# A change to a kernel

A Trainium2 kernel in raw Bass. Each change is traced through the code before it is run; then its result is given, and at the end why.

## The inputs

From the reference program:

~~~python
D_MODEL = 1024
BATCH = 1
SEQ = 256
DEPTH = 1
N_MEM = 256
SB_HEADS = 8
SB_HEAD_DIM = 64
SB_WIDTH = SB_HEADS * SB_HEAD_DIM
ML_HEADS = 4
ML_HEAD_DIM = 128
ML_WIDTH = ML_HEADS * ML_HEAD_DIM
ML_CONV = 4
ML_CHUNK = 128
XA_HEADS = 4
XA_HEAD_DIM = 128
XA_WIDTH = XA_HEADS * XA_HEAD_DIM
N_BRANCH = 3
D_FF = 2816
FF_CONV = 3
Q_BLOCK = 128
EPS = 1e-6
IN_SIZES = (SB_WIDTH, SB_WIDTH, SB_WIDTH, ML_WIDTH, ML_WIDTH, ML_WIDTH, ML_WIDTH,
            ML_HEADS, ML_HEADS, XA_WIDTH, N_BRANCH * D_MODEL)
IN_TOTAL = sum(IN_SIZES)
DEPTH_2 = 2
MEM_LEN = 256
HG_HEADS = 8
HG_KDIM = 128
HG_VDIM = 128
HG_QK_W = HG_HEADS * HG_KDIM
HG_WIDTH = HG_HEADS * HG_VDIM
HG_CHUNK = 64
MLA_HEADS = 8
MLA_NOPE = 64
MLA_ROPE = 32
MLA_VDIM = 64
MLA_WIDTH = MLA_HEADS * MLA_VDIM
MLA_Q_RANK = 256
MLA_KV_RANK = 128
ROPE_THETA = 10000.0
MEM_HEADS = 4
MEM_HDIM = 128
MEM_WIDTH = MEM_HEADS * MEM_HDIM
MIX_WIDTH = HG_WIDTH + MLA_WIDTH + MEM_WIDTH
IN_WIDTH = sum(IN_SIZES_2)
RMS_EPS = 1e-6
def setup_inputs(seed=0):
    out = dict(first_inputs(seed))
    for name, value in second_inputs(seed + 1).items():
        if name != "x":
            out[name + "_2"] = value
    return out
def setup_inputs(seed=0):
    import zlib
    import numpy as np
    out = dict(_drawn_inputs(seed))
    spreads = {}
    factors = {'g_mix': 3.499,
     'ml_conv_b': 8.0,
     'ml_b_i': 64.0,
     'ml_g_out': 8.0,
     'g_mem': 8.0,
     'xa_g_q': 8.0,
     'xa_g_k': 8.0,
     'g_ffn': 3.784,
     'ff_conv_b': 7.596,
     'mem_2': 6.149,
     'hgrn_lb_logits_2': 4.042,
     'hgrn_out_norm_2': 8.0,
     'mla_q_norm_2': 8.0,
     'mla_kv_norm_2': 8.0,
     'w_mla_uq_2': 4.52,
     'w_mla_uk_2': 5.019,
     'w_mla_uv_2': 2.892,
     'w_mem_k_2': 6.875,
     'w_mem_v_2': 5.94}
    for name, (base, spread) in spreads.items():
        noise = np.random.default_rng([zlib.crc32(name.encode()), seed]).standard_normal(out[name].shape)
        drawn = base * np.exp(spread * noise) if base else spread * noise
        out[name] = __import__('jax').numpy.asarray(drawn.astype(out[name].dtype))
    for name, factor in factors.items():
        out[name] = (out[name] * factor).astype(out[name].dtype)
    return out
~~~

## The kernel

This version passes the check below. Parts that the changes do not touch are left out, as marked.

~~~python
import contextlib
import math
import numpy as np
import concourse.bass as bass
from concourse import mybir
F32 = mybir.dt.float32
F32R = mybir.dt.float32r
U32 = mybir.dt.uint32
I32 = mybir.dt.int32
ALU = mybir.AluOpType
ACT = mybir.ActivationFunctionType
AX = mybir.AxisListType
P = 128
SEQ, DM = 256, 1024
NB = SEQ // P
KT = DM // P
# ... lines 17 to 23 left out
FT = D_FF // P
HG_H, HG_D = 8, 128
# ... lines 26 to 28 left out
TRI = P + P + P
HALVES = (64, 32, 16, 8, 4, 2, 1)
SMALL = HALVES[2:]
def constants():
# ... lines 33 to 56 left out
    at, n = {}, 0
    for name, a in parts.items():
        at[name] = (n, n + a.shape[1])
# ... lines 60 to 69 left out
    return np.ascontiguousarray(table), at, np.ascontiguousarray(tree.reshape(P, -1))
# ... lines 71 to 75 left out
PARAM_NAMES = {"block1": ("g_mix", "g_mem", "g_ffn", "ml_conv_w", "ml_conv_b"), "ffn": ("ff_conv_w", "ff_conv_b"),
               "heads": ("xa_g_q", "xa_g_k", "hgrn_out_norm_2", "mla_q_norm_2", "mla_kv_norm_2"), "logits": ("hgrn_lb_logits_2",)}
PARAMS = {"block1": 0, "ffn": 8 * KT, "heads": 8 * KT + 8 * FT, "logits": 8 * KT + 8 * FT + 10,
# ... lines 79 to 96 left out
def block1_groups(a):
    w = a["w_in"][0]
    o = {}
    at = 0
    for name, n in (("sbq", 512), ("sbk", 512), ("sbv", 512), ("mlq", 512), ("mlk", 512), ("mlv", 512),
                    ("mlo", 512), ("if", 8), ("xaq", 512), ("gate", 3 * DM)):
        o[name] = at
        at += n
# ... lines 105 to 122 left out
def layer_groups(a, L):
    w = a["w_in_2"][L]
    o = {}
    at = 0
    for name, n in (("hgq", DM), ("hgf", DM), ("hgi", DM), ("hgg", DM), ("ckv", Q_RANK + KV_RANK + ROPE),
                    ("mlag", 512), ("memq", 512), ("memg", 512)):
        o[name] = at
        at += n
# ... lines 131 to 140 left out
    at = [name for name, _ in groups].index("hgg0")
    groups[at:] = [("mlaout0", mlaout[0]), ("hgo0", []), ("hgg0", hg["hgg0"]), ("hgo1", []), ("hgg1", hg["hgg1"]), ("hgo2", []),
                   ("mlaout1", mlaout[1])]
# ... lines 144 to 151 left out
class Signals:
    def __init__(self, new):
# ... lines 154 to 252 left out
        self.mla_yh = new("mla_yh")
        self.mla_yl = new("mla_yl")
        self.hg_l = new("hg_l")
        self.hg_n = new("hg_n")
        self.hg_x = new("hg_x")
        self.hg_u = new("hg_u")
        self.hg_v = new("hg_v")
        self.hg_f = new("hg_f")
        self.hg_lt = new("hg_lt")
        self.hg_lh = new("hg_lh")
        self.hg_ll = new("hg_ll")
        self.hg_d = new("hg_d")
        self.hg_e = new("hg_e")
        self.hg_z = new("hg_z")
# ... lines 267 to 272 stand in the diff
        self.hg_sc = new("hg_sc")
        self.hg_yl = new("hg_yl")
        self.hg_sq = new("hg_sq")
        self.hg_ss = new("hg_ss")
        self.hg_r = new("hg_r")
        self.hg_y = new("hg_y")
        self.hg_yh = new("hg_yh")
        self.ln_v = new("ln_v")
        self.ln_r = new("ln_r")
        self.ln_s = new("ln_s")
        self.eps_ok = new("eps_ok")
        self.merged = new("merged")
STAGES1, STAGES2 = 6, 5
TURN1 = {"h": (0, 0), "ml": (4, 8), "merged": (6, 12), "ffn": (10, 20), "end": (14, 28)}
TURN2 = {"x": (0, 0), "c": (4, 8), "end": (6, 11)}
UNITS = 8
def stack_kernel(nc, a, out):
    groups = [((None, name), ps) for name, ps in block1_groups(a)]
    for L in range(LAYERS):
# ... lines 292 to 295 left out
    for key, ps in groups:
# ... lines 297 to 299 left out
        elif key[1] == "memq":
            runs = [((key[0], name), b, b + 2) for b in (0, 2) for name in ("memq", "memg")]
        elif key[1] == "hgi1":
            runs = [(key, 0, 3), ((key[0], "mlaout0"), 0, 2), (key, 3, 4)]
        elif key[1] in ("hgout1", "memg", "mlaout0"):
# ... lines 305 to 315 left out
    with ctx:
# ... lines 317 to 323 left out
        y_hi = sb("y_hi", [P, FT, SEQ], F32R)
        y_lo = sb("y_lo", [P, FT, SEQ], F32R)
# ... lines 326 to 333 left out
        stat = sb("stat", [P, 256])
# ... lines 335 to 339 left out
        mix = ctx.enter_context(nc.psum_tensor("mix", [P, 4, 512], F32))
# ... lines 341 to 344 left out
        cols2 = par[:, PARAMS["ffn"]:PARAMS["heads"]].rearrange("p (v k) -> p v k", k=2 * FT)
        cols3 = par[:, PARAMS["heads"]:PARAMS["logits"]]
# ... lines 347 to 352 left out
        def ar(at, *dims):
            v = arena[:, at:at + math.prod(dims)]
# ... lines 355 to 371 left out
            def link(ins):
                count[0] += 1
                ins.then_inc(sem, 1)
                eng.wait_ge(sem, count[0])
# ... lines 376 to 381 left out
        def bank(name, L=None):
            return proj[place[L, name] % 2][:, :, :]
        def tiles(name, L=None):
            return bank(name, L).rearrange("p b (j t) -> p (b j) t", t=SEQ)
        def stage(n, L):
            return s.mixed, n if L is None else STAGES1 + STAGES2 * L + n
# ... lines 388 to 421 left out
        AT, AC = ar(0, HG_H, TRI), ar(3072, 16, 32)
        HZ = [ar(4096 + n * 2048, 4, 2, SEQ) for n in range(2)]
        HQT, HKT, HV, HGT = ar(14336, 8, SEQ), ar(10240, 8, SEQ), ar(12288, NB, DM), ar(8192, 8, SEQ)
        LNG, LNB = ar(12288, DM), ar(13312, DM)
        LF_hi = y_hi[:, 0:8, :].rearrange("p k t -> p (k t)").rearrange("p (b d) -> p b d", b=NB)
        LF_lo = y_lo[:, 0:8, :].rearrange("p k t -> p (k t)").rearrange("p (b d) -> p b d", b=NB)
        C_hi, C_lo = y_hi[:, 8:11, :], y_lo[:, 8:11, :]
        MEM_hi, MEM_lo = y_hi[:, 14:22, :], y_lo[:, 14:22, :]
        TREE_IN = ar(12288, 2048)
        def halves(mul, u, i):
            l = 4 * (u % 2) + i
            half = P if l == 0 else HALVES[l - 1]
            heads = slice(u // 2 * 2, u // 2 * 2 + 2)
            z = HZ[u % 2][:, i, :, :].rearrange("p h t -> p (h t)").rearrange("p (n s x) -> p n s x", s=2, x=half)
            k, q = HKT[:, heads, :], HQT[:, heads, :]
            kq = bass.AP(tensor=k.tensor, offset=k.offset, ap=[k.ap[0], [2 * half, SEQ // half], [q.offset - k.offset + half, 2], [1, half]])
            return mul(z, z, kq, ALU.mult)
        def pair_of(v, p):
            return v[:, 2 * p:2 * p + 2, :]
        def both(v, b_step, n):
            return bass.AP(tensor=v.tensor, offset=v.offset, ap=[v.ap[0], [TRI, 2], [b_step, 2], [1, n]])
        block = ctx.enter_context(nc.Block())
        @block.sync
        def _(sp):
            for c, loads in enumerate(pieces):
                if c in (0, 2):
                    half = slice(c * KT // 4, c * KT // 4 + KT // 2)
                    sp.dma_start(MEM[:, half, :], a["mem"][:, half, :]).then_inc(s.mem_rest if c else s.mem_in, 16)
# ... lines 450 to 459 left out
            for c in range(2):
                cols = slice(c * 512, (c + 1) * 512)
                sp.wait_ge(s.ln_x, 4 * LAYERS - 1 + c)
                sp.dma_start(out[0, P:SEQ, cols], X[:, 1, cols]).then_inc(s.out_done, 16)
            sp.wait_ge(s.out_done, 48)
        @block.gpsimd
        def _(pool):
            pool.wait_ge(s.w_lo, 4 * SLOTS)
            pool.dma_start(TREE_IN[:, :], a["tree"]).then_inc(s.tree_in, 16)
            pool.dma_start(gout[:, :], a["ml_g_out"].rearrange("l h d -> l (h d)").to_broadcast([P, 512])).then_inc(s.rows_in, 16)
            pool.dma_start(posi[:, :], a["positions"]).then_inc(s.rows_in, 16)
            mem2 = a["mem_2"]
            pool.wait_ge(s.ml_s, 1)
            pool.dma_start(MEM2_AT[None], mem2).then_inc(s.mem2_in, 16)
            for L in range(LAYERS):
                if L + 1 < LAYERS:
                    pool.wait_ge(*(stage(6, None) if L == 0 else stage(STAGES2, L - 1)))
# ... lines 477 to 483 stand in the diff
                pool.dma_start(LNB[:, :], a["ln_b_2"][L:L + 1, :].to_broadcast([P, DM])).then_inc(s.ln_in, 16)
# ... lines 485 to 491 stand in the diff
                    pe.wait_ge(evac[g % 2], g // 2)
                o_feature, o_token = tiles(name, L), bank(name, L)
                total = sum(piece_dims(loads)[0] for loads in ps)
                seen = sum(piece_dims(loads)[0] for loads in ps[:begin_at])
                k0 = tile0 + seen
                for n in range(begin_at, end_at):
                    loads = ps[n]
                    slot = at[n] % SPLIT
                    pe.wait_ge(s.w_lo, at[n] + 1)
                    k, cols = piece_dims(loads)
                    if ready is not None:
                        ready(seen + k)
                    wh = whi[slot][:, 0:k * cols].rearrange("p (k c) -> p k c", c=cols)
                    wl = wlo[slot][:, 0:k * cols].rearrange("p (k c) -> p k c", c=cols)
                    last = None
                    if name.rstrip("0123456789") in FEATURE_MAJOR:
                        rows = min(cols, P)
                        for j in range(cols // rows):
                            o = o_feature[0:rows, j, :]
                            for i in range(k):
                                begin, end = seen + i == 0, seen + i == total - 1
                                wc = slice(j * rows, (j + 1) * rows)
                                mm(o, wh[:, i, wc], hi[:, k0 + i, :], start=begin and j % 2 == 0, stop=False, skip_group_check=True)
                                mm(o, wh[:, i, wc], lo[:, k0 + i, :], start=False, stop=False, skip_group_check=True)
                                last = mm(o, wl[:, i, wc], hi[:, k0 + i, :], start=False, stop=end, skip_group_check=True)
                    else:
                        for b in range(NB):
                            o = o_token[:, b, 0:cols]
                            tb = slice(b * P, (b + 1) * P)
                            for i in range(k):
                                begin, end = seen + i == 0, seen + i == total - 1
                                mm(o, hi[:, k0 + i, tb], wh[:, i, :], start=begin, stop=False)
                                mm(o, hi[:, k0 + i, tb], wl[:, i, :], start=False, stop=False)
# ... lines 525 to 530 stand in the diff
            def project_by_block(name, L, hi, lo, begin_at, half):
                ps, at, o_token = shape[L, name], number[L, name], bank(name, L)
                for b in range(NB):
                    tb = slice(b * P, (b + 1) * P)
                    k0 = sum(piece_dims(loads)[0] for loads in ps[:begin_at])
                    for n in range(begin_at, len(ps)):
                        pe.wait_ge(s.w_lo, at[n] + 1)
                        k, cols = piece_dims(ps[n])
                        wh = whi[at[n] % SPLIT][:, 0:k * cols].rearrange("p (k c) -> p k c", c=cols)
                        wl = wlo[at[n] % SPLIT][:, 0:k * cols].rearrange("p (k c) -> p k c", c=cols)
                        o = o_token[:, b, 0:cols]
                        for i in range(k):
                            end = n == len(ps) - 1 and i == k - 1
                            mm(o, hi[:, k0 + i, tb], wh[:, i, :], start=False, stop=False)
                            mm(o, hi[:, k0 + i, tb], wl[:, i, :], start=False, stop=False)
                            last = mm(o, lo[:, k0 + i, tb], wh[:, i, :], start=False, stop=end)
                        if b == NB - 1:
                            last.then_inc(s.w_used, 1)
                        elif n == len(ps) - 1:
                            last.then_inc(half, 1)
                        k0 += k
            def turn(n, src, tile0=0):
                for k in range(tile0, tile0 + n):
                    for b in range(NB):
                        last = nc.tensor.transpose(mix[:, k // 2, (k % 2) * SEQ + b * P:(k % 2) * SEQ + (b + 1) * P], src(k, b), ident)
                    if k % 2 or k == tile0 + n - 1:
# ... lines 557 to 576 left out
            def values(V, W, heads):
                for hh, h in enumerate(heads):
# ... lines 579 to 582 left out
            project("xak", None, MEM_hi, MEM_lo, ready=lambda k: pe.wait_ge(s.mem_lo, k))
# ... lines 584 to 609 left out
            for grp, more in enumerate((("mlq", "mlk"), ("mlv", "mlo"))):
# ... lines 611 to 615 left out
                for hh in range(4):
                    h = 4 * grp + hh
                    rows = slice(64 * (h % 2), 64 * (h % 2) + 64)
# ... lines 619 to 661 left out
            project("out00", None, y_hi, y_lo, 4)
# ... lines 663 to 668 left out
            project("out01", None, y_hi, y_lo, 4)
# ... lines 670 to 683 left out
            for c in range(2):
                project(f"out2{c}", None, y_hi, y_lo, 0)
            for c in range(2):
                project(f"gate1{c}", None, act_hi, act_lo)
            for c in range(2):
                project(f"out1{c}", None, y_hi, y_lo, 8)
# ... lines 690 to 694 left out
            project("o0", None, act_hi, act_lo, ready=lambda k: pe.wait_ge(s.merged_lo, k))
# ... lines 696 to 700 left out
            project("up0", None, act_hi, act_lo, ready=lambda k: pe.wait_ge(s.ffn_lo, k))
            for c in range(1, FT // 2):
                project(f"up{c}", None, act_hi, act_lo)
            project("down0", None, y_hi, y_lo, ready=lambda k: pe.wait_ge(s.ff_l, (k + 1) // 2))
            project("down1", None, y_hi, y_lo, part=(0, 5))
            def layer(L):
# ... lines 707 to 709 left out
                if L == 0:
                    pe.wait_ge(*out_of("down0", None))
                    turn(KT // 2, lambda k, b: X[:, b, k * P:(k + 1) * P], 0)
                    project("down1", None, y_hi, y_lo, part=(5, 11), half=s.tok_half)
                    project("memq", L, act_hi, act_lo, ready=x_ready, part=(0, 2))
# ... lines 715 to 717 left out
                    project("memq", L, act_hi, act_lo, ready=x_ready, part=(2, 4))
                    project("memg", L, act_hi, act_lo, part=(2, 4))
                else:
# ... lines 721 to 723 left out
                    for part in ((0, 2), (2, 4)):
                        project("memq", L, act_hi, act_lo, ready=x_ready, part=part)
# ... lines 726 to 736 left out
                for c in range(2):
                    project(f"memout{c}", L, y_hi, y_lo)
# ... lines 739 to 786 left out
                def turn_logs(half):
                    for b in range(NB):
                        for j in range(4):
                            last = nc.tensor.transpose(mix[:, 2 + b, j * P:(j + 1) * P], HL[:, 4 * half + j, b * P:(b + 1) * P], ident)
# ... lines 791 to 793 left out
                def decays(u, begin, end):
                    pair, four = u // 2, u % 2
                    if u % 4 == 0 and begin == 0:
                        pe.wait_ge(s.hg_ll, 4 * L + (4 if u else 2))
                    for i in range(begin, end):
                        n, h, b = 4 * u + i, 2 * pair + i // 2, i % 2
                        if n >= 2:
                            pe.wait_ge(s.hg_e, 32 * L + n - 1)
                        o = mix[:, n % 2, :]
                        levels = tree[:, b, 4 * four:4 * four + 4, :].rearrange("p l t -> p (l t)")
                        mm(o, LF_hi[:, b, h * P:(h + 1) * P], levels, start=True, stop=False)
                        mm(o, LF_lo[:, b, h * P:(h + 1) * P], levels, start=False, stop=True).then_inc(s.hg_d, 1)
                pe.wait_ge(s.hg_f, L + 1)
                turn_logs(0)
                pe.wait_ge(s.mla_yl, L + 1)
                project("mlaout0", L, y_hi, y_lo, 8, part=(0, 1))
                pe.wait_ge(s.mla_g, 2 * L + 2)
                decays(0, 0, 2)
                turn_logs(1)
                pe.wait_ge(*stage(4, L))
# ... lines 814 to 849 stand in the diff
                    pe.wait_ge(s.hg_at, 4 * L + p + 1)
                    if p % 2 == 0:
                        pe.wait_ge(*out_of(f"hgi{p // 2}", L))
                    if p < 3:
                        g = place[L, f"hgo{p}"]
                        pe.wait_ge(evac[g % 2], g // 2)
                    for hd in range(2):
                        h = 2 * p + hd
                        o = pair_bank(p)[:, 0, hd * SEQ:(hd + 1) * SEQ]
                        mm(o, HV[:, 0, h * P:(h + 1) * P], AT[:, h, 0:SEQ], start=True, stop=False)
                        last = mm(o[:, P:SEQ], HV[:, 1, h * P:(h + 1) * P], AT[:, h, SEQ:TRI], start=False, stop=True)
                    last.then_inc(s.hg_o, 1)
                def squares(p):
                    pe.wait_ge(s.hg_sq, 4 * L + p + 1)
                    mm(pair_bank(p)[:, 1, :], ones, pair_of(HKT, p), start=True, stop=True).then_inc(s.hg_ss, 1)
                def y_ready(k):
# ... lines 866 to 871 stand in the diff
                        gates(4)
                    elif u < 7:
                        gates(u + 1)
                    else:
                        project("mlaout1", L, y_hi, y_lo, 8, part=(0, 1))
                    decays(u, 2, 4)
                    if u == 4:
# ... lines 879 to 894 stand in the diff
                squares(3)
                project("hgout0", L, y_hi, y_lo, ready=y_ready, part=(1, 3))
                project("hgout1", L, y_hi, y_lo, part=(0, 1))
                project("hgout0", L, y_hi, y_lo, ready=y_ready, part=(3, 4))
                if L + 1 < LAYERS:
                    project("hgout1", L, y_hi, y_lo, part=(1, 4), half=s.tok_half)
                else:
                    project_by_block("hgout1", L, y_hi, y_lo, 1, s.tok_half)
                if L + 1 < LAYERS:
                    pe.wait_ge(s.mem2_ok, L + 2)
                    project("memk", L, MEM_hi, MEM_lo)
            pe.wait_ge(s.tree_ok, 1)
            for L in range(LAYERS):
                layer(L)
        @block.scalar
        def _(act):
# ... lines 911 to 941 left out
            def turned(what, L, n, dst, scale, at=0):
                banks, _ = TURN1[what] if L is None else TURN2[what]
                if L is not None:
                    banks += TURN1["end"][0] + TURN2["end"][0] * L
                for k in range(at, at + n):
# ... lines 947 to 960 left out
            def attend_out(i, PB, y0, gated):
                for n in range(2):
# ... lines 963 to 968 left out
                    fn(y_hi[:, y0 + 2 * n:y0 + 2 * n + 2, :], src, ACT.Copy).then_inc(s.at_yh, 1)
# ... lines 970 to 1032 left out
            for grp in range(2):
# ... lines 1034 to 1052 left out
                fn(y_hi[:, 4 + 2 * grp:6 + 2 * grp, :], mix[:, 0, :].rearrange("p (j t) -> p j t", t=SEQ), ACT.Copy).then_inc(s.sb_yh, 1)
# ... lines 1054 to 1060 left out
            def gate(br, c, before=None):
                if before is not None:
# ... lines 1063 to 1078 left out
            turned("ml", None, 4, y_hi[:, 8:12, :], lambda k: 1.0)
# ... lines 1080 to 1103 left out
            def hidden_upper(c):
                act.wait_ge(s.ff_m, c + 1)
                fn(y_hi[:, 2 * c:2 * c + 2, :], FG[c % 2], ACT.Copy).then_inc(s.ff_h, 1)
# ... lines 1107 to 1123 left out
            def layer(L):
# ... lines 1125 to 1152 left out
                leave("hgq0", L, HQT[:, 0:4, :])
# ... lines 1154 to 1166 left out
                def below_one(half):
                    h = slice(4 * half, 4 * half + 4)
                    act.wait_ge(*out_of(f"hgf{half}", L))
                    link(fn(HT[:, h, :], HF[:, h, :], ACT.Abs))
                    return fn(HT[:, h, :], HT[:, h, :], ACT.Exp, scale=-1.0)
                def below_bound(half):
                    h = slice(4 * half, 4 * half + 4)
                    act.wait_ge(s.hg_u, 2 * L + half + 1)
                    return fn(HX[:, h, :], HX[:, h, :], ACT.Exp, scale=-1.0)
                def shares(grp):
                    act.wait_ge(s.mla_m, 2 * L + grp + 1)
                    for hh in range(4):
                        for b, cols in enumerate((slice(0, P), slice(P, TRI))):
# ... lines 1180 to 1185 left out
                def latent_out(grp):
                    act.wait_ge(s.mla_g, 2 * L + grp + 1)
                    fn(y_hi[:, 8 + 2 * grp:10 + 2 * grp, :], LY[grp], ACT.Copy).then_inc(s.mla_yh, 1)
# ... lines 1189 to 1206 left out
                leave("hgq1", L, HQT[:, 4:8, :])
# ... lines 1208 to 1214 left out
                def log_forget(half):
                    act.wait_ge(s.hg_lt, 2 * L + half + 1)
                    for b in range(NB):
                        fn(LF_hi[:, b, half * 512:half * 512 + 512], mix[:, 2 + b, :], ACT.Copy).then_inc(s.hg_lh, 1)
                def keys(b, e):
                    act.wait_ge(s.hg_n, L + 1)
                    for j in range(b, e):
                        fn(HKT[:, j, :], HKT[:, j, :], ACT.Exp, bias=cur[:, 12 + j:13 + j]).then_inc(s.hg_x, 1)
                def weights(u, b, e):
                    if u >= 2 and b == 0:
                        act.wait_ge(s.hg_pr, 8 * L + u - 1)
                    for i in range(b, e):
                        act.wait_ge(s.hg_d, 32 * L + 4 * u + i + 1)
                        fn(HZ[u % 2][:, :, i // 2, (i % 2) * P:(i % 2 + 1) * P], mix[:, i % 2, :].rearrange("p (l t) -> p l t", l=4), ACT.Exp).then_inc(s.hg_e, 1)
                def pair_bank(p):
                    return bank(f"hgo{p}", L) if p < 3 else mix[:, 0:2, :]
                def square(p):
                    act.wait_ge(s.hg_o, 4 * L + p + 1)
                    fn(pair_of(HKT, p), pair_bank(p)[:, 0, :].rearrange("p (h t) -> p h t", h=2), ACT.Square).then_inc(s.hg_sq, 1)
                def sums(p):
                    act.wait_ge(s.hg_ss, 4 * L + p + 1)
                    act.wait_ge(s.hg_w, 4 * L + p + 1)
                    fn(pair_of(HKT, p), pair_bank(p)[:, 1, :].rearrange("p (h t) -> p h t", h=2), ACT.Copy).then_inc(out_of(f"hgo{p}", L)[0], 1)
                def rounded(p):
                    act.wait_ge(s.hg_y, 4 * L + p + 1)
                    fn(pair_of(y_hi, p), pair_of(HQT, p), ACT.Copy).then_inc(s.hg_yh, 1)
# ... lines 1241 to 1253 left out
                for u in range(1, UNITS):
# ... lines 1255 to 1282 left out
                link(logs(HKT[:, 0:4, :], HKT[:, 0:4, :]))
                roots(HKT[:, 0:4, :]).then_inc(s.hg_r, 2)
                square(2)
                nc.scalar.preload_act_table(ACT.Ln)
                split_until(ahead_of("mlaout1", L, 0))
# ... lines 1288 to 1290 left out
                logs(pair_of(HKT, 2), pair_bank(2)[:, 1, :].rearrange("p (h t) -> p h t", h=2)).then_inc(out_of("hgo2", L)[0], 1)
# ... lines 1292 to 1294 left out
                roots(pair_of(HKT, 2)).then_inc(s.hg_r, 1)
                split_until(ahead_of("mlaout1", L, 1))
# ... lines 1297 to 1299 left out
                link(logs(pair_of(HKT, 3), pair_bank(3)[:, 1, :].rearrange("p (h t) -> p h t", h=2)))
                roots(pair_of(HKT, 3)).then_inc(s.hg_r, 1)
# ... lines 1302 to 1312 left out
        def _(dve):
            tt, ts, stt = nc.vector.tensor_tensor, nc.vector.tensor_scalar, nc.vector.scalar_tensor_tensor
            copy = nc.vector.tensor_copy
            split = [0]
            def split_until(n):
                while split[0] < n:
# ... lines 1319 to 1321 left out
                    tt(wlo[c % SPLIT][:, 0:w], raw[c % SLOTS][:, 0:w], f32(whi[c % SPLIT][:, 0:w]), ALU.subtract).then_inc(s.w_lo, 1)
# ... lines 1323 to 1328 left out
            def turned(what, L, n, hi, lo, scale, at=0, each=None):
                _, ntiles = TURN1[what] if L is None else TURN2[what]
                if L is not None:
                    ntiles += TURN1["end"][1] + TURN2["end"][1] * L
                for k in range(at, at + n):
                    if k % 2 == 0:
                        dve.wait_ge(s.tr_hi, ntiles + min(k + 2, at + n))
                    src = mix[:, k // 2, (k % 2) * SEQ:(k % 2 + 1) * SEQ]
                    if scale is None:
                        last = tt(lo[:, k, :], src, f32(hi[:, k, :]), ALU.subtract)
                    else:
                        last = stt(lo[:, k, :], src, scale(k), f32(hi[:, k, :]), ALU.mult, ALU.subtract)
                    if each is not None:
# ... lines 1342 to 1354 left out
            def attend_out(i, PB, y0, gate):
                for n in range(2):
                    hs = slice(2 * n, 2 * n + 2)
                    src = mix[:, n, :].rearrange("p (h t) -> p h t", h=2)
                    if gate is not None:
# ... lines 1360 to 1363 left out
                    y = slice(y0 + 2 * n, y0 + 2 * n + 2)
                    last = tt(y_lo[:, y, :], src, f32(y_hi[:, y, :]), ALU.subtract)
# ... lines 1366 to 1376 left out
            def mem_lower(tiles):
                for k in tiles:
                    if k % 2 == 0:
                        dve.wait_ge(s.mem_hi, k + 2)
                    stt(MEM_lo[:, k, :], MEM[:, k, :], cols1[:, 1, k:k + 1], f32(MEM_hi[:, k, :]), ALU.mult, ALU.subtract).then_inc(s.mem_lo, 1)
# ... lines 1382 to 1406 left out
            tt(LBX[:, 0:8], logits[:, 0, :], logits[:, 1, :], ALU.subtract)
            tt(LBX[:, 8:16], logits[:, 1, :], logits[:, 0, :], ALU.subtract).then_inc(s.lb_a, 1)
            nc.vector.memset(cur[:, 4:12], NEG)
            nc.vector.memset(cur[:, 12:20], 0.0)
            copy(cur[:, 0:1], cols3[:, 2:3])
            copy(cur[:, 1:3], cols3[:, 4:6])
            copy(cur[:, 3:4], cols3[:, 8:9])
            dve.wait_ge(s.rows_in, 32)
            posf, ang, k = stat[:, 128:130], stat[:, 130:162], stat[:, 162:194]
            link(copy(posf, posi[:, :]))
# ... lines 1417 to 1420 left out
            link(copy(turns[:, :], k))
            link(copy(k, turns[:, :]))
            for part in TURN_PARTS:
                link(stt(ang, k, -part, ang, ALU.mult, ALU.add))
# ... lines 1425 to 1433 left out
            link(stt(LBX, LBX, 0.0, LBL, ALU.max, ALU.add))
            ts(lb[:, :, :].rearrange("p v k -> p (v k)"), LBX, -1.0, None, ALU.mult)
            attend_out(0, XP, 0, None).then_inc(s.mixed, 1)
            def convolve(taps):
                for d in taps:
                    for j in range(8):
                        if d == 0:
                            last = ts(CV[:, j, :], PRE[:, j, :], cols1[:, 6, j:j + 1], cols1[:, 7, j:j + 1], ALU.mult, ALU.add)
                        else:
                            last = stt(CV[:, j, d:SEQ], PRE[:, j, 0:SEQ - d], cols1[:, 6 - d, j:j + 1], CV[:, j, d:SEQ], ALU.mult, ALU.add)
# ... lines 1444 to 1446 left out
            for grp, more in enumerate((("mlq", "mlk"), ("mlv", "mlo"))):
# ... lines 1448 to 1451 left out
                link(tt(SBB, SBB, SBA, ALU.subtract))
# ... lines 1453 to 1464 left out
                y = slice(4 + 2 * grp, 6 + 2 * grp)
                tt(y_lo[:, y, :], mix[:, 0, :].rearrange("p (j t) -> p j t", t=SEQ), f32(y_hi[:, y, :]), ALU.subtract)\
# ... lines 1467 to 1470 left out
            copy(ROWS[0][0:8, :], tiles("if")[0:8, 0, :]).then_inc(out_of("if", None)[0], 1)
# ... lines 1472 to 1479 left out
            link(stt(LF.rearrange("p (b h) -> p b h", b=NB), IF[:, :, 4:8], 0.0, l8, ALU.min, ALU.subtract))
# ... lines 1481 to 1484 left out
            tt(acol.rearrange("p (b h) -> p b h", b=NB), IF[:, :, 0:4], mix[:, 2, 0:8].rearrange("p (b h) -> p b h", b=NB), ALU.subtract)
# ... lines 1486 to 1488 left out
            for n in range(8):
                d = 1 << n
                copy(r4[dst][:, 0:d], r4[src][:, 0:d])
# ... lines 1492 to 1497 left out
            copy(emt, mix[:, 2, 16:24])
# ... lines 1499 to 1503 left out
            def branch(br, c):
                name, cols = f"out{br}{c}", slice(c * 512, (c + 1) * 512)
# ... lines 1506 to 1517 left out
            link(stt(MLW, mix[:, 0:4, 0:TRI], ML_D ** -0.5, MLD, ALU.mult, ALU.mult))
# ... lines 1519 to 1541 left out
            turned("ml", None, 4, y_hi[:, 8:12, :], y_lo[:, 8:12, :], None).then_inc(s.mixed, 1)
            split_until(pieces_until("gate21", None))
            dve.wait_ge(s.mem2_hi, 1)
            tt(MEM_lo, MEM2_AT[None], f32(MEM_hi), ALU.subtract).then_inc(s.mem2_ok, 1)
# ... lines 1546 to 1567 left out
            def hidden_lower(c):
                dve.wait_ge(s.ff_h, c + 1)
                y = slice(2 * c, 2 * c + 2)
                tt(y_lo[:, y, :], FG[c % 2], f32(y_hi[:, y, :]), ALU.subtract).then_inc(s.ff_l, 1)
            for c in range(FT // 2):
# ... lines 1573 to 1577 left out
                for d in (1, 2):
                    for j in range(4):
                        t = 2 * c + j % 2 + FT * (j // 2)
                        u = FU[c % 2][:, j, d:SEQ]
                        last = stt(u, tiles(name)[:, j, 0:SEQ - d], cols2[:, 2 - d, t:t + 1], u, ALU.mult, ALU.add)
# ... lines 1583 to 1590 left out
            def layer(L):
# ... lines 1592 to 1632 left out
                for b in range(NB):
# ... lines 1634 to 1640 left out
                    tt(t1, r[0], r[1], ALU.subtract)
# ... lines 1642 to 1650 left out
                    tt(k1, v[0], v[1], ALU.subtract)
                    link(tt(k2, v[2], v[3], ALU.add))
                    last = copy(LK[:, b, :, NOPE:QK_D], over(t, MLA_H))
                last.then_inc(s.mla_r, 1)
                if L + 1 < LAYERS:
                    dve.wait_ge(s.mem2_hi, L + 2)
                    tt(MEM_lo, MEM2_AT[L], f32(MEM_hi), ALU.subtract).then_inc(s.mem2_ok, 1)
                def bound_gap(half):
                    dve.wait_ge(*out_of(f"hgf{half}", L))
                    h = slice(4 * half, 4 * half + 4)
                    for j in range(4 * half, 4 * half + 4):
                        last = ts(HX[:, j, :], HF[:, j, :], cur[:, 4 + j:5 + j], None, ALU.subtract)
                    link(last)
                    stt(HX[:, h, :], HX[:, h, :], -1.0, HX[:, h, :], ALU.mult, ALU.max).then_inc(s.hg_u, 1)
# ... lines 1665 to 1667 left out
                def maxima(grp):
                    dve.wait_ge(s.mla_s, 2 * L + grp + 1)
                    link(stt(LS, mix[:, 0:4, 0:TRI], QK_D ** -0.5, over(cst("hide"), 4), ALU.mult, ALU.add))
# ... lines 1671 to 1682 left out
                def latent_lower(grp, signal):
                    dve.wait_ge(s.mla_yh, 2 * L + grp + 1)
                    y = slice(8 + 2 * grp, 10 + 2 * grp)
                    tt(y_lo[:, y, :], LY[grp], f32(y_hi[:, y, :]), ALU.subtract).then_inc(signal, 1)
                def logs_lower(half):
                    for b in range(NB):
                        dve.wait_ge(s.hg_lh, 4 * L + 2 * half + b + 1)
                        cols = slice(half * 512, half * 512 + 512)
                        tt(LF_lo[:, b, cols], mix[:, 2 + b, :], f32(LF_hi[:, b, cols]), ALU.subtract).then_inc(s.hg_ll, 1)
# ... lines 1692 to 1695 left out
                link(stt(HT, HF, 0.0, HT, ALU.min, ALU.subtract))
# ... lines 1697 to 1702 left out
                for j in range(HG_H):
                    last = ts(HL[:, j, :], HF[:, j, :], cur[:, 4 + j:5 + j], 0.0, ALU.subtract, ALU.min)
# ... lines 1705 to 1708 left out
                link(tt(HX, HX, HL, ALU.subtract))
                tt(HL, HT, HX, ALU.add).then_inc(s.hg_f, 1)
                split_until(ahead_of("hgi0", L, 2))
                latent_gated(1)
                split_until(ahead_of("hgi0", L, 3))
                logs_lower(0)
                latent_lower(1, s.mixed)
                split_until(ahead_of("hgi1", L, 0))
                dve.wait_ge(s.mla_pt, 2 * L + 2)
                tt(HKT, HT, HF, ALU.subtract).then_inc(s.hg_n, 1)
                logs_lower(1)
                dve.wait_ge(*done("mlaout0", L))
                tt(X[:, :, 0:512], bank("mlaout0", L), X[:, :, 0:512], ALU.add).then_inc(out_of("mlaout0", L)[0], 1)
                split_until(ahead_of("hgi1", L, 1))
                def factors(u):
                    dve.wait_ge(s.hg_e, 32 * L + 4 * u + 4)
# ... lines 1725 to 1732 stand in the diff
                        dve.wait_ge(s.hg_cp, 8 * L + u)
                    pair = u // 2
                    heads = slice(2 * pair, 2 * pair + 2)
                    ac = AC[:, 4 * pair:4 * pair + 4, :]
# ... lines 1737 to 1753 stand in the diff
                    dve.wait_ge(s.hg_cp, 8 * L + 2 * p + 2)
                    for j in range(4):
                        rows = slice(32 * j, 32 * j + 32)
                        last = copy(both(AT[rows, heads, 32 * j:32 * j + 32], SEQ, 32), AC[rows, 4 * p:4 * p + 4, :].rearrange("p (h b) t -> p h b t", b=2))
                    last.then_inc(s.hg_at, 1)
                def gated(p):
                    dve.wait_ge(s.hg_sq, 4 * L + p + 1)
                    o = bank(f"hgo{p}", L)[:, 0, :] if p < 3 else mix[:, 0, :]
                    tt(pair_of(HQT, p), o.rearrange("p (h t) -> p h t", h=2), pair_of(HGT, p), ALU.mult).then_inc(s.hg_w, 1)
                def scaled(p):
                    dve.wait_ge(s.hg_r, 4 * L + max(p + 1, 2))
                    dve.wait_ge(s.hg_w, 4 * L + p + 1)
                    stt(pair_of(HQT, p), pair_of(HQT, p), cur[:, 0:1], pair_of(HKT, p), ALU.mult, ALU.mult).then_inc(s.hg_y, 1)
                def lower(p):
                    dve.wait_ge(s.hg_yh, 4 * L + p + 1)
                    tt(pair_of(y_lo, p), pair_of(HQT, p), f32(pair_of(y_hi, p)), ALU.subtract).then_inc(s.hg_yl, 1)
                for u in range(UNITS):
                    if u == 5:
                        dve.wait_ge(*out_of("hgg0", L))
                        gated(0)
                    if u == 6:
                        gated(1)
                    factors(u)
# ... lines 1777 to 1783 stand in the diff
                    if u in (2, 4, 6):
                        diagonal(u // 2 - 1)
                    if u in (1, 2, 3):
                        split_until(ahead_of("hgg0", L, u - 1))
                    if u == 4:
                        split_until(ahead_of("hgg1", L, 0))
                    if u in (5, 6):
                        split_until(ahead_of("hgg1", L, u - 3))
                keep(UNITS - 1)
                dve.wait_ge(*out_of("hgg1", L))
                gated(2)
                scaled(0)
                diagonal(3)
                lower(0)
                split_until(ahead_of("mlaout1", L, 0))
                scaled(1)
                dve.wait_ge(*done("mlaout1", L))
                tt(X[:, :, 512:1024], bank("mlaout1", L), X[:, :, 512:1024], ALU.add).then_inc(out_of("mlaout1", L)[0], 1)
                lower(1)
                gated(3)
                scaled(2)
                split_until(ahead_of("mlaout1", L, 1))
                lower(2)
                split_until(ahead_of("hgout0", L, 0))
                scaled(3)
                lower(3)
                add_to_x("hgout0", L)
                def normed(b):
# ... lines 1812 to 1820 stand in the diff
                        stt(X[:, b, cols], X[:, b, cols], r, LNB[:, cols], ALU.mult, ALU.add).then_inc(s.ln_x, 1)
                st = stat[:, 128:152].rearrange("p (b c s) -> p b c s", b=NB, c=2)
                dve.wait_ge(*out_of("hgout0", L))
                for b in range(NB):
                    nc.vector.bn_stats(st[:, b, 0, :], X[:, b, 0:512])
                if L + 1 < LAYERS:
                    copy(cur[:, 0:1], cols3[:, 3:4])
                    copy(cur[:, 1:3], cols3[:, 6:8])
                    copy(cur[:, 3:4], cols3[:, 9:10])
                    copy(cur[:, 4:20], lb[:, :, :].rearrange("p v k -> p (v k)"))
                split_until(pieces_until("hgout1", L))
                for b in range(NB):
                    if b:
                        dve.wait_ge(*done("hgout1", L))
# ... lines 1835 to 1874 left out
~~~

## The check

Each version is built for the chip and then run in the instruction-level simulator with its race detector on. The run must end, and the outputs must be finite and agree with the reference within bounds. A version can fail by a data race, a semaphore race, a deadlock, NaN or inf, wrong values, a read of memory that it has not written, or a refusal by the build. The simulator fills memory that was never written with NaN and refuses most reads of bytes that still belong to an earlier tile.

## Change 1, to the kernel above

~~~diff
--- before.py
+++ after.py
@@ -267,6 +267,7 @@
         self.hg_zero = new("hg_zero")
         self.hg_pr = new("hg_pr")
         self.hg_cp = new("hg_cp")
+        self.hg_outer = new("hg_outer")
         self.hg_at = new("hg_at")
         self.hg_o = new("hg_o")
         self.hg_w = new("hg_w")
@@ -477,7 +478,7 @@
                     pool.dma_start(MEM2_AT[L], mem2).then_inc(s.mem2_in, 16)
                 pool.wait_ge(s.hg_lt, 2 * L + 2)
                 pool.wait_ge(s.hg_n, L + 1)
-                pool.wait_ge(s.hg_z, 8 * L + 1)
+                pool.wait_ge(s.hg_z, 32 * L + 4)
                 nc.gpsimd.memset(arena[:, 0:3584], 0.0).then_inc(s.hg_zero, 1)
                 pool.wait_ge(s.hg_o, 4 * L + 4)
                 pool.dma_start(LNG[:, :], a["ln_g_2"][L:L + 1, :].to_broadcast([P, DM])).then_inc(s.ln_in, 16)
@@ -485,7 +486,7 @@
         @block.tensor
         def _(pe):
             mm = nc.tensor.matmul
-            def project(name, L, hi, lo, tile0=0, ready=None, part=None, half=None):
+            def project(name, L, hi, lo, tile0=0, ready=None, part=None, half=None, amid=None):
                 g, ps, at = place[L, name], shape[L, name], number[L, name]
                 begin_at, end_at = part or (0, len(ps))
                 if g >= 2 and begin_at == 0:
@@ -525,6 +526,8 @@
                                 last = mm(o, lo[:, k0 + i, tb], wh[:, i, :], start=False, stop=end)
                             if half is not None and n == len(ps) - 1 and b == 0:
                                 last.then_inc(half, 1)
+                            if amid is not None and b == 0:
+                                amid()
                     last.then_inc(s.w_used, 1)
                     k0 += k
                     seen += k
@@ -814,36 +817,46 @@
                 project("mlaout0", L, y_hi, y_lo, 8, part=(1, 2))
                 decays(0, 2, 4)
                 project("hgi1", L, act_hi, act_lo, part=(3, 4))
-                def products(u):
-                    pair, four = u // 2, u % 2
-                    pe.wait_ge(s.hg_z, 8 * L + u + 1)
+                def inner(u, levels):
                     low = 0 if u == UNITS - 1 else 2
-                    if 0 < u < UNITS - 1:
-                        pe.wait_ge(s.hg_cp, 8 * L + u)
-                    elif u == 0:
-                        pe.wait_ge(s.hg_ll, 4 * L + 4)
-                    Z = HZ[u % 2]
                     for hd in range(2):
-                        h = 2 * pair + hd
-                        if four == 0:
-                            z = Z[:, 0, hd, :]
-                            last = mm(mix[:, 2, hd * P:(hd + 1) * P], z[:, 0:P], z[:, P:SEQ], start=True, stop=True)
-                            for b in range(NB):
-                                z = Z[:, 1, hd, b * P:(b + 1) * P]
-                                at = SEQ + (2 * hd + b) * 64
-                                mm(mix[0:64, 2, at:at + 64], z[:, 0:64], z[:, 64:P], start=True, stop=True)
-                                z, at = Z[:, 2, hd, b * P:(b + 1) * P], (2 * hd + b) * 32
-                                for n in range(2):
-                                    mm(mix[64 * n:64 * n + 32, 3, at:at + 32], z[:, 64 * n:64 * n + 32], z[:, 64 * n + 32:64 * n + 64], start=True, stop=True)
-                        for l in ((3,) if four == 0 else (4, 5, 6, 7, 8)):
-                            zk, zq = (Z[:, l % 4, hd, :],) * 2 if l < 8 else (HKT[:, h, :], HQT[:, h, :])
-                            at_bank, at = (3, P) if l == 3 else (low, (l - 4) * P) if l < 8 else (low + 1, 0)
+                        h = 2 * (u // 2) + hd
+                        for l in levels:
+                            zk, zq = (HZ[u % 2][:, l % 4, hd, :],) * 2 if l < 8 else (HKT[:, h, :], HQT[:, h, :])
+                            at_bank, at = (3, (l // 8 + 1) * P) if l in (3, 8) else (low, (l - 4) * P)
                             at += hd * 64
                             for b in range(NB):
                                 for j in range(4):
                                     t = slice(b * P + 32 * j, b * P + 32 * j + 32)
                                     last = mm(mix[32 * j:32 * j + 32, at_bank, at + 32 * b:at + 32 * b + 32], zk[:, t], zq[:, t], start=True, stop=True)
-                    last.then_inc(s.hg_pr, 1)
+                    return last
+                def outer_products(u):
+                    pe.wait_ge(s.hg_z, 32 * L + 4 * u + 4)
+                    if u:
+                        pe.wait_ge(s.hg_cp, 8 * L + u)
+                    else:
+                        pe.wait_ge(s.hg_ll, 4 * L + 4)
+                    inner(u, (8,))
+                    Z = HZ[0]
+                    for hd in range(2):
+                        z = Z[:, 0, hd, :]
+                        mm(mix[:, 2, hd * P:(hd + 1) * P], z[:, 0:P], z[:, P:SEQ], start=True, stop=True)
+                        for b in range(NB):
+                            z = Z[:, 1, hd, b * P:(b + 1) * P]
+                            at = SEQ + (2 * hd + b) * 64
+                            mm(mix[0:64, 2, at:at + 64], z[:, 0:64], z[:, 64:P], start=True, stop=True)
+                            z, at = Z[:, 2, hd, b * P:(b + 1) * P], (2 * hd + b) * 32
+                            for n in range(2):
+                                mm(mix[64 * n:64 * n + 32, 3, at:at + 32], z[:, 64 * n:64 * n + 32], z[:, 64 * n + 32:64 * n + 64], start=True, stop=True)
+                    inner(u, (3,)).then_inc(s.hg_pr, 1)
+                def early_products(u):
+                    pe.wait_ge(s.hg_z, 32 * L + 4 * u + 2)
+                    pe.wait_ge(s.hg_outer, 4 * L + u // 2 + 1)
+                    inner(u, (4, 5))
+                def late_products(u):
+                    pe.wait_ge(s.hg_z, 32 * L + 4 * u + 4)
+                    pe.wait_ge(s.hg_cp, 8 * L + u)
+                    inner(u, (6, 7)).then_inc(s.hg_pr, 1)
                 def pair_bank(p):
                     return bank(f"hgo{p}", L) if p < 3 else mix[:, 0:2, :]
                 def outputs(p):
@@ -866,6 +879,8 @@
                     pe.wait_ge(s.hg_yl, 4 * L + k // 2)
                 for u in range(1, UNITS):
                     decays(u, 0, 2)
+                    if u % 2 == 0:
+                        early_products(u - 1)
                     if u < 4:
                         gates(u - 1)
                     elif u == 4:
@@ -879,16 +894,19 @@
                         squares(0)
                     if u in (3, 5):
                         outputs(u // 2 - 1)
-                    products(u - 1)
+                    if u % 2:
+                        outer_products(u - 1)
+                    else:
+                        late_products(u - 1)
                     if u == 3:
                         gates(3)
                     if u == 4:
                         gates(5)
                     if u == 6:
                         squares(1)
+                early_products(UNITS - 1)
                 outputs(2)
-                products(UNITS - 1)
-                project("mlaout1", L, y_hi, y_lo, 8, part=(1, 2))
+                project("mlaout1", L, y_hi, y_lo, 8, part=(1, 2), amid=lambda: late_products(UNITS - 1))
                 squares(2)
                 outputs(3)
                 project("hgout0", L, y_hi, y_lo, ready=y_ready, part=(0, 1))
@@ -1725,8 +1743,16 @@
                     if u % 2 == 0:
                         dve.wait_ge(s.hg_x, 8 * L + u + 2)
                     for i in range(4):
-                        last = halves(tt, u, i)
-                    last.then_inc(s.hg_z, 1)
+                        if u % 2 and i == 2:
+                            keep_widest(u - 1)
+                        halves(tt, u, i).then_inc(s.hg_z, 1)
+                def keep_widest(u):
+                    heads = slice(u, u + 2)
+                    dve.wait_ge(s.hg_pr, 8 * L + u + 1)
+                    if u == 0:
+                        dve.wait_ge(s.hg_zero, L + 1)
+                    copy(AT[:, heads, P:SEQ], mix[:, 2, 0:SEQ].rearrange("p (h t) -> p h t", h=2))
+                    copy(both(AT[0:64, heads, 64:P], SEQ, 64), mix[0:64, 2, SEQ:512].rearrange("p (h b t) -> p h b t", h=2, b=2)).then_inc(s.hg_outer, 1)
                 def keep(u):
                     dve.wait_ge(s.hg_pr, 8 * L + u + 1)
                     if u == UNITS - 1:
@@ -1737,17 +1763,17 @@
                     def masked(l, src):
                         return nc.vector.copy_predicated(ac, over(level[:, l - 3, :], 4), src.rearrange("p (n t) -> p n t", n=4))
                     if u % 2 == 0:
-                        copy(AT[:, heads, P:SEQ], mix[:, 2, 0:SEQ].rearrange("p (h t) -> p h t", h=2))
-                        copy(both(AT[0:64, heads, 64:P], SEQ, 64), mix[0:64, 2, SEQ:512].rearrange("p (h b t) -> p h b t", h=2, b=2))
                         for n in range(2):
                             rows = slice(64 * n, 64 * n + 32)
                             copy(both(AT[rows, heads, 64 * n + 32:64 * n + 64], SEQ, 32), mix[rows, 3, 0:P].rearrange("p (h b t) -> p h b t", h=2, b=2))
-                        last = masked(3, mix[:, 3, P:2 * P])
+                        link(masked(3, mix[:, 3, P:2 * P]))
+                        last = masked(8, mix[:, 3, 2 * P:3 * P])
                     else:
                         low = 0 if u == UNITS - 1 else 2
                         for l in range(4, 8):
-                            link(masked(l, mix[:, low, (l - 4) * P:(l - 3) * P]))
-                        last = masked(8, mix[:, low + 1, 0:P])
+                            last = masked(l, mix[:, low, (l - 4) * P:(l - 3) * P])
+                            if l < 7:
+                                link(last)
                     last.then_inc(s.hg_cp, 1)
                 def diagonal(p):
                     heads = slice(2 * p, 2 * p + 2)
@@ -1777,7 +1803,6 @@
                     if u == 0:
                         split_until(ahead_of("mlaout0", L, 0))
                     if u == 1:
-                        dve.wait_ge(s.hg_zero, L + 1)
                         split_until(ahead_of("hgi1", L, 3))
                     if u:
                         keep(u - 1)
@@ -1812,9 +1837,9 @@
                     r, x = stat[:, 76 + b:77 + b], X[:, b, :]
                     dve.wait_ge(s.ln_in, 32 * L + 32)
                     dve.wait_ge(s.ln_v, 2 * L + b + 1)
+                    stt(x, x, stat[:, 72 + 2 * b:73 + 2 * b], LNG, ALU.subtract, ALU.mult).then_inc(s.ln_s, 1)
                     dve.wait_ge(s.ln_r, 2 * L + b + 1)
                     nc.vector.reciprocal(r, r).then_inc(s.ln_s, 1)
-                    stt(x, x, stat[:, 72 + 2 * b:73 + 2 * b], LNG, ALU.subtract, ALU.mult).then_inc(s.ln_s, 1)
                     dve.wait_ge(s.ln_s, 4 * L + 2 * b + 2)
                     for c in range(2):
                         cols = slice(c * 512, (c + 1) * 512)
~~~

### Trace

1. Hunks in order.
 - A new semaphore `hg_outer`.
 - The pool's wait moves from `8 * L + 1` to `32 * L + 4`.
 - `project` gains `amid`, called after token block 0.
 - `products` becomes `inner`, `outer_products`, `early_products` and `late_products`. Level 8 moves from the odd unit's `low + 1` bank to bank 3, columns 256:384, in the even unit.
 - The PE unit loop and tail are reordered, and `late_products(7)` goes inside `mlaout1`.
 - `factors` increments `hg_z` four times per unit and calls the new `keep_widest` before half 2 of odd units.
 - `keep` loses the two widest copies and moves level 8 to even units.
 - The `hg_zero` wait moves into `keep_widest(0)`.
 - `normed` puts the X `stt` ahead of the `ln_r` wait.

2. `hg_z` counts. There are 8 units of 4 halves, so 32 per layer. Unit 0 ends at 4, matching the pool's `32 * L + 4`. Unit 1 gives 6 after halves 0 and 1, and 8 at its end. Unit 7 gives 30 and 32. Only DVE increments, and its queue is strict FIFO by the Trainium skill's PSUM page. `early_products(1)` waits 6 and reads `HZ[1][:, 0]` and `[:, 1]` for levels 4 and 5, which are exactly halves 0 and 1. Levels 6 and 7 wait 8. These agree.

3. `hg_pr` counts. The PE emits outer(0), early(1), late(1), outer(2), ..., outer(6), early(7), late(7). One increment per unit, in unit order. `weights(u)` waits `8 * L + u - 1` before rewriting `HZ[u % 2]`: `weights(3)` waits 2, which is late(1). Could early(1) still be reading HZ[1]? The TensorE page states that matmuls complete in program order, and early(1) precedes late(1). Covered.

4. Bank 2 handover, unit 0 to 1. outer(0) writes bank 2 columns 0:512 and bank 3 columns 0:384, then brings `hg_pr` to 1. `keep_widest(0)` waits 1, reads all of bank 2, and increments `hg_outer` to 1 on its second copy. early(1) waits `hg_outer` at `u // 2 + 1` = 1, then writes bank 2 columns 0:256. For u = 3, 5, 7 the waits are 2, 3, 4, against keep_widest(2), (4), (6). No DVE read of bank 2 remains when the PE enters it.

5. Does DVE read bank 2 later, while early(1) writes it? `keep(0)` now reads only `mix[rows, 3, 0:P]`, `mix[:, 3, P:2 * P]` and `mix[:, 3, 2 * P:3 * P]`. late(1) writes bank 2 columns 256:512 after `hg_cp` 1. outer(2) enters banks 2 and 3 after `hg_cp` 2, which is keep(1). So bank 3 belongs to DVE during keep(0) and bank 2 to PE. The split by bank holds; outer(0) also still waits `hg_ll` for the log transposes.

6. Unit 7 uses bank 0, which `decays` also uses. Could early(7) strike it while ACT reads n = 28 or 30? early(7) waits `hg_z` 30, and `factors(7)` starts with a wait on `hg_e` at 32 * L + 32, so all exponentials have left. `outputs(3)` writes bank 0 next but waits `hg_at` 4, after keep(7) and `diagonal(3)`. Bank 0 is safe.

7. Addresses. Level 3 gives `(3 // 8 + 1) * P` = 128, level 8 gives 256, both in bank 3; the last index is 256 + 64 + 32 + 32 = 384. The narrow products use 0:128. Four row groups of 32 fill all 128 partitions, so the masked reads see written data. Every matmul has start and stop, so cleared bits hurt no open sum.

8. Level 8 now reads HKT and HQT in outer(0). `factors(0)` waits `hg_x` 8L + 2, keys 0 and 1, before its halves, and outer waits on these. `square(p)` and `gated(p)` overwrite those tensors only after `outputs(p)`. In keep, level 8 is copied before 4 to 7 rather than after; each predicated copy selects its own `level[:, l - 3]`. The mask table is in left-out lines; as levels of one halving tree they do not overlap, so order does not matter.

9. AT and AC. `keep_widest(0)` waits `hg_zero` before its writes, and keep(0) follows it on DVE. AT regions: columns P:SEQ; rows 0:64 at columns 64:128 of each block; rows 64n to 64n + 32 at columns 64n + 32 on. They do not overlap. On AC, odd keeps follow `hg_pr` from late(u), which waited `hg_cp` for keep(u - 1); the links order the rest.

10. Cycles inside the loop. early(1) at PE u = 2 needs hg_e 8 (decays(1), already issued), outer(0) (already issued) and the pool memset, whose `hg_z` is 4. early(5) at u = 6 needs factors(5), behind `gated(0)`, whose outputs(0) was issued at u = 3. early(7) needs factors(7), behind DVE's split for `hgg1` piece 3, consumed at PE u = 6 by `gates(7)`. All lie earlier in PE order.

11. Tail: can `late_products(7)` starve inside `mlaout1`? It runs after `pe.wait_ge(s.w_lo, at[n] + 1)` for piece 1. DVE's keep(7) waits `hg_pr` 8, so piece 1 must be split before keep(7), by `split_until(ahead_of("hgg1", L, 3))` at u = 6. `ahead_of` is left out. Is its lead at least two pieces? At PE u = 5, `gates(6)` precedes `decays(5, 2, 4)`, which factors(5) needs, while DVE's last split before that is `ahead_of("hgg1", L, 0)`. With four pieces per group, hgg1 piece 2 was thus ready from piece 0: a lead of two. Piece 3 plus two is mlaout1 piece 1, since `hgo2` has none. No cycle follows.

12. `amid` fires once: part (1, 2) has one piece, b = 0. The group is token-major, as `tt(X[:, :, 0:512], bank("mlaout0", L), ...)` shows for its sibling. Its accumulation is in `proj`, late(7) in `mix`. `last` is reassigned by block 1 before `w_used`. `outputs(2)` needs `hg_at` 3, from DVE u = 6.

13. `normed`. `stt` needs the mean (`ln_v` wait) and LNG (`ln_in` wait), both kept ahead. The reciprocal keeps its `ln_r` wait. `4 * L + 2 * b + 2` still counts both before X and r are read. ACT's `ln_r` code is left out; it appears to work on `stat`, not X.

14. The riskiest access is early(7) and late(7) in bank 0 with late placed inside `mlaout1`; `dve.wait_ge(s.hg_e, 32 * L + 4 * u + 4)` closes the bank question and the split lead of two closes the cycle. For the shared bank 2, the `hg_outer` wait closes it. No fault was found; the forecast is that it passes, with left-out ACT lines as the remaining doubt.

Verdict before the run: it passes the check (chance of passing: 85 in 100).

### Result

The version passed the check. It also gave the right result on a Trainium2 chip.

## Why change 1 passed

A near version failed with a data race:

~~~text
PsumBankConflict: PSUM bank conflict (core 0): PE WRITE(mix) and the earlier DVE READ(mix) both use PSUM bank 6, partitions 0-31, and nothing orders them: the earlier instruction is DVE instruction #639 and engine PE is only synchronized with DVE instructions through #634.
Prior Instruction I-11171 : DVE TensorCopy wait:S[hg_pr]>=1 out=[dt.float32@arena_set+64:[[16384, 64], [384, 2], [256, 2], [1, 64]]] in=[dt.float32@mix_set+1280:[[2048, 64], [1, 256]]] 
[cut]
~~~

From that version to this one:

~~~diff
--- before.py
+++ after.py
@@ -1752,5 +1752,6 @@
                     if u == 0:
                         dve.wait_ge(s.hg_zero, L + 1)
-                    copy(AT[:, heads, P:SEQ], mix[:, 2, 0:SEQ].rearrange("p (h t) -> p h t", h=2)).then_inc(s.hg_outer, 1)
+                    copy(AT[:, heads, P:SEQ], mix[:, 2, 0:SEQ].rearrange("p (h t) -> p h t", h=2))
+                    copy(both(AT[0:64, heads, 64:P], SEQ, 64), mix[0:64, 2, SEQ:512].rearrange("p (h b t) -> p h b t", h=2, b=2)).then_inc(s.hg_outer, 1)
                 def keep(u):
                     dve.wait_ge(s.hg_pr, 8 * L + u + 1)
@@ -1763,5 +1764,4 @@
                         return nc.vector.copy_predicated(ac, over(level[:, l - 3, :], 4), src.rearrange("p (n t) -> p n t", n=4))
                     if u % 2 == 0:
-                        copy(both(AT[0:64, heads, 64:P], SEQ, 64), mix[0:64, 2, SEQ:512].rearrange("p (h b t) -> p h b t", h=2, b=2))
                         for n in range(2):
                             rows = slice(64 * n, 64 * n + 32)
~~~

It holds because PSUM bank 2 of `mix` is fully released before the odd unit's early products write it. `outer_products(u)` fills bank 2 columns 0:512. In `keep_widest`, DVE copies columns 0:256, then columns 256:512 of rows 0:64, and only the second copy carries `.then_inc(s.hg_outer, 1)`. `early_products` waits `pe.wait_ge(s.hg_outer, 4 * L + u // 2 + 1)` before it writes levels 4 and 5, which for units 1, 3 and 5 go into bank 2, columns 0:256 (unit 7 uses bank 0).

The near version put the increment on the first copy and left the second in `keep`, behind that increment. The message names that read: a DVE `TensorCopy` with `wait:S[hg_pr]>=1`, 64 partitions, input at `mix_set+1280`. PE was synchronized with DVE only through #634, and the read was #639. The PE write is likely the first of `early_products(1)`; the message does not print that instruction.

Columns 0:256 and 256:512 do not overlap, yet they conflict. The message states the rule by bank and partitions, and the Trainium skill's PSUM page says the same: guard by bank × quadrant, since a different address in the same bank and quadrant still collides.

The trace in hindsight. The forecast was right. Steps 4 and 5 decided it: `hg_outer` rises on the second copy, and `keep` of an even unit then reads bank 3 alone. Step 8 rested on the left-out mask table and `keys` call order, step 13 on left-out ACT code, and step 11 inferred the lead of `ahead_of`, which is not printed. The pass settles these for the simulator run: no deadlock arose inside `mlaout1`, and no wrong values came from moving level 8.

To carry over. When a wait for a whole unit is split so that PE may enter a PSUM bank earlier, check that the releasing increment does not come ahead of the last read of that bank and quadrant by the other engine, counting reads of other columns.
